# A change to a kernel

A Trainium2 kernel in Tile for eight cores. Each change is traced through the code before it is run; then its result is given, and at the end why.

## The inputs

From the reference program:

~~~python
D_MODEL = 1024
BATCH = 1
SEQ = 256
DEPTH = 2
DEC_BATCH = 1
DEC_SEQ = 256
PAST_LEN = 128
HA = 8
D_NOPE = 64
D_ROPE = 32
D_V = 64
D_CQ = 384
D_C = 256
ROPE_BASE = 10000.0
QB = 128
MLA_SCALE = (D_NOPE + D_ROPE) ** -0.5
HB = 8
KVB = 2
GQ = HB // KVB
HD = 64
WINDOW = 128
WB = 128
WIN_SCALE = HD ** -0.5
NUM_BUCKETS = 32
MAX_DIST = 128
N_GROUPS = 4
EPG = 8
N_EXPERTS = N_GROUPS * EPG
TOP_K = 2
D_EXPERT = 256
MOE_BLK = 256
SPLITS = [D_CQ, D_CQ + D_C, D_CQ + D_C + D_ROPE,
          D_CQ + D_C + D_ROPE + HB * HD,
          D_CQ + D_C + D_ROPE + HB * HD + KVB * HD,
          D_CQ + D_C + D_ROPE + HB * HD + 2 * KVB * HD,
          D_CQ + D_C + D_ROPE + HB * HD + 2 * KVB * HD + D_MODEL]
N_IN = SPLITS[-1] + D_MODEL
EPS = 1e-6
NEG = -1e30
kernel_name = 'hybrid_mla_wingqa_hiermoe_encoder'
_drawn_inputs = setup_float32
def setup_float32(seed: int = 0) -> dict:
    key = jax.random.key(0)
    ks = jax.random.split(key, 24)
    L, D, F, E = DEPTH, D_MODEL, D_EXPERT, N_EXPERTS
    def nrm(k, shape, scale):
        return jax.random.normal(k, shape, jnp.float32) * scale
    return {
        'x_prompt': nrm(ks[0], (BATCH, SEQ, D), 1.0),
        'x_sample': nrm(ks[1], (DEC_BATCH, DEC_SEQ, D), 1.0),
        'rel_bias': nrm(ks[2], (NUM_BUCKETS, HB), 0.5),
        'ln_mix': 1.0 + nrm(ks[3], (L, D), 0.02),
        'w_in': nrm(ks[4], (L, D, N_IN), D ** -0.5),
        'ln_cq': 1.0 + nrm(ks[5], (L, D_CQ), 0.02),
        'ln_ckv': 1.0 + nrm(ks[6], (L, D_C), 0.02),
        'w_uq': nrm(ks[7], (L, D_CQ, HA * (D_NOPE + D_ROPE)), D_CQ ** -0.5),
        'w_ukv': nrm(ks[8], (L, D_C, HA * (D_NOPE + D_V)), D_C ** -0.5),
        'w_oa': nrm(ks[9], (L, HA * D_V, D), (HA * D_V) ** -0.5),
        'sink': nrm(ks[10], (L, HB), 0.5),
        'w_ob': nrm(ks[11], (L, HB * HD, D), (HB * HD) ** -0.5),
        'w_out': nrm(ks[12], (L, D, D), D ** -0.5),
        'ln_ffn': 1.0 + nrm(ks[13], (L, D), 0.02),
        'w_gr': nrm(ks[14], (L, D, N_GROUPS), D ** -0.5),
        'b_gr': nrm(ks[15], (L, N_GROUPS), 0.01),
        'w_er': nrm(ks[16], (L, D, E), D ** -0.5),
        'b_er': nrm(ks[17], (L, E), 0.01),
        'w_gate': nrm(ks[18], (L, E, D, F), D ** -0.5),
        'w_up': nrm(ks[19], (L, E, D, F), D ** -0.5),
        'w_down': nrm(ks[20], (L, E, F, D), F ** -0.5),
        'ln_final': 1.0 + nrm(ks[21], (D,), 0.02),
    }
def setup_float32(seed=0):
    import zlib
    import numpy as np
    out = dict(_drawn_inputs(seed))
    spreads = {}
    factors = {'ln_mix': 3.139,
     'ln_cq': 4.628,
     'sink': 41.064,
     'b_gr': 11.657,
     'ln_final': 20.648,
     'b_er': 3.184}
    for name, (base, spread) in spreads.items():
        noise = np.random.default_rng([zlib.crc32(name.encode()), seed]).standard_normal(out[name].shape)
        drawn = base * np.exp(spread * noise) if base else spread * noise
        out[name] = __import__('jax').numpy.asarray(drawn.astype(out[name].dtype))
    for name, factor in factors.items():
        out[name] = (out[name] * factor).astype(out[name].dtype)
    return out
def setup_inputs():
    return {k: jnp.asarray(v).astype(jnp.bfloat16) for k, v in setup_float32(0).items()}
~~~

## The kernel

This version passes the check below. Parts that the changes do not touch are left out, as marked.

~~~python
import math
import numpy as np
import ml_dtypes
import concourse.bass as bass
import concourse.tile as tile
from concourse import mybir
from concourse.kernels.custom_comms.mesh import tile_mesh_allgather_device, tile_mesh_alltoall_device
BF = mybir.dt.bfloat16
HF = mybir.dt.float16
F32 = mybir.dt.float32
I32 = mybir.dt.int32
ALU = mybir.AluOpType
ACTF = mybir.ActivationFunctionType
AX = mybir.AxisListType
CORES = [list(range(8))]
ALLAX = ("core_a", "core_b", "hbm")
L = 2
EPS = 1e-6
MLA_SCALE = 96 ** -0.5
SLOT = 64
WIN = 4
BIG = 1024.0
NEG = -1e30
C_CQ, C_CKV, C_KR, C_QB, C_KB, C_VB, C_GA, C_GB = 0, 384, 640, 672, 1184, 1312, 1440, 2464
def input_shard_spec():
    return {
        "x_prompt": (None, ("core_b", "hbm"), None),
        "x_sample": (None, ("core_b", "hbm"), None),
        "w_gate": (None, ALLAX, None, None),
        "w_up": (None, ALLAX, None, None),
        "w_down": (None, ALLAX, None, None),
    }
def bc(ap, axis, n):
    shp = list(ap.shape)
    shp[axis] = n
    return ap.broadcast_to(shp)
def _bucket(rel):
    n = np.abs(rel)
    nf = np.maximum(n, 1).astype(np.float32)
    v = np.log(nf / np.float32(8)) / np.float32(math.log(16.0)) * np.float32(8)
    large = np.minimum(8 + v.astype(np.int32), 15)
    return np.where(rel > 0, 16, 0) + np.where(n < 8, n, large)
def _tables():
    rel = np.arange(-255, 257)
    oh = np.zeros((33, 512), np.float32)
    oh[_bucket(rel), np.arange(512)] = 8.0
    oh[:32][:, np.abs(rel) > 128] = 0.0
    oh[32] = np.where(np.abs(rel) > 128, NEG, 0.0)
    inv = np.float32(10000.0) ** (-np.arange(0, 32, 2, dtype=np.float32) / np.float32(32))
    ang = np.arange(256, dtype=np.float32)[:, None] * inv[None, :]
    cos, sin = np.cos(ang).astype(np.float32).T, np.sin(ang).astype(np.float32).T
    cs = np.zeros((4, 32, 2, 64), np.float32)
    for b in range(4):
        t = slice(64 * b, 64 * b + 64)
        cs[b, :16, 0] = cos[:, t]
        cs[b, 16:, 0] = cos[:, t]
# ... lines 57 to 61 left out
    idn = np.eye(128, dtype=np.float32)
    tri = np.triu(np.ones((64, 64), np.float32), 1)
    cst = np.zeros((128, 128 + 128 + 128 + 64), np.float32)
    cst[:, :128] = idn
    cst[:64, 128:192] = tri
    cst[:64, 192:256] = tri
    for i in range(2):
        cst[64 * i:64 * i + 64, 256 + 64 * i:320 + 64 * i] = np.eye(64)[::-1]
    cst[:, 384:448] = np.arange(64)[None] - BIG
    return oh, cs.reshape(128, 128), sel.reshape(128, 128), cst
def kernel(tc, ins, outs):
    nc = tc.nc
    PE, V, S, G, SY = nc.tensor, nc.vector, nc.scalar, nc.gpsimd, nc.sync
# ... lines 75 to 81 left out
    bias_d = nc.dram_tensor("bias_scratch", [8, 320], BF)
# ... lines 83 to 86 left out
    with ExitStack() as es:
        cpool = es.enter_context(tc.sbuf_pool(name="const", bufs=1))
        wpool = es.enter_context(tc.sbuf_pool(name="wd", bufs=1))
        mpool = es.enter_context(tc.sbuf_pool(name="wm", bufs=4))
        ap = es.enter_context(tc.sbuf_pool(name="act", bufs=1))
        pp = es.enter_context(tc.psum_pool(name="ps", bufs=7))
        fp_pool = es.enter_context(tc.psum_pool(name="psf", bufs=1))
        es.enter_context(tc.manual_schedule(engines={mybir.EngineType.PE, mybir.EngineType.Activation, mybir.EngineType.DVE}))
        inflight = []
        win_now = [WIN]
        SYNC = mybir.DependencyInfo(mybir.DependencyClass.Sync, mybir.DependencyReason.DATA)
        holds = {}
        def wload(out, in_, hold=None):
            d = SY.dma_start(out=out, in_=in_)
            w = win_now[0]
            if holds.get(hold):
                tc.add_manual_dep(d.ins, holds[hold].pop().name, SYNC, reason="exchange first")
            if len(inflight) >= w:
                tc.add_manual_dep(d.ins, inflight[-w].name, SYNC, reason="load window")
            inflight.append(d.ins)
        def bank(shape, dt=F32, name="bank"):
            return pp.tile(shape, dt, name=name, tag="bank")
        xa = ap.tile([64, 2, 1024], BF, name="xa", tag="t4", bufs=5)
        SY.dma_start(out=xa[:, 0, :], in_=ins["x_prompt"][0])
        SY.dma_start(out=xa[:, 1, :], in_=ins["x_sample"][0])
        rb = cpool.tile([33, 8], BF, name="rb")
        V.memset(rb[32:33, :], 1.0)
        oht = cpool.tile([33, 320], BF, name="oht")
        cst = cpool.tile([128, 384], HF, name="cst")
        S.dma_start(out=cst[:], in_=cst_d[:, :])
        sel = cpool.tile([64, 2, 64], BF, name="sel")
        S.dma_start(out=sel[:], in_=sel_d[bass.ds(ps4 * 64, 64), :].rearrange("p (a b) -> p a b", a=2))
        gv = cpool.tile([64, 128], BF, name="gv")
        V.memset(gv[:], 0.0)
        S.dma_start(out=gv[0:16, :], in_=ins["ln_mix"].rearrange("l (k p) -> (l k) p", p=128))
        G.dma_start(out=gv[16:22, :], in_=ins["ln_cq"].rearrange("l (k p) -> (l k) p", p=128))
        G.dma_start(out=gv[22:26, :], in_=ins["ln_ckv"].rearrange("l (k p) -> (l k) p", p=128))
        G.dma_start(out=rb[0:32, :], in_=ins["rel_bias"][:, :])
        G.dma_start(out=oht[:], in_=oh_d[:, bass.ds(192 - pb * 64, 320)])
        gv2 = cpool.tile([64, 128], BF, name="gv2")
        V.memset(gv2[:], 0.0)
        ones = cpool.tile([128, 128], BF, name="ones")
        V.memset(ones[:], 1.0)
        one32 = cpool.tile([128, 128], F32, name="one32")
        V.memset(one32[:], 1.0)
        mhalf = cpool.tile([128, 1], F32, name="mhalf")
        V.memset(mhalf[:], -0.5)
        warm = cpool.tile([128, 512], BF, name="warm")
        V.memset(warm[:], 0.0)
        wps = fp_pool.tile([128, 512], F32, name="wps")
        def fill(n):
            for _ in range(n):
                PE.matmul(wps[:], lhsT=warm[:, 0:128], rhs=warm[:], start=True, stop=True)
        cstb = cpool.tile([128, 128], BF, name="cstb")
        V.tensor_copy(cstb[:], cst[:, 0:128])
        identb = cstb[:]
        id32 = cpool.tile([128, 128], F32, name="id32")
        V.tensor_copy(id32[:], cst[:, 0:128])
        flipb = cpool.tile([128, 128], BF, name="flipb")
        V.tensor_copy(flipb[:], cst[:, 256:384])
        ident = cst[:, 0:128]
        tri2 = cst[0:64, 128:256]
        gain = cpool.tile([128, 2, 64], F32, name="gain")
        bias = cpool.tile([128, 4, 256], BF, name="bias")
        sink8 = cpool.tile([128, 2, 4], F32, name="sink8")
        browb = cpool.tile([128, 2, 36], F32, name="browb")
        fill(12)
        x = ap.tile([128, 8, 64], F32, name="x", tag="x", bufs=2)
        xps = bank([128, 8, 64])
        for k in range(8):
            for m in range(2):
                PE.matmul(xps[:, k, :], lhsT=xa[:, m, k * 128:(k + 1) * 128], rhs=sel[:, m, :], start=(m == 0), stop=(m == 1))
        gps = bank([128, 64], BF)
        PE.transpose(gps[:], gv[:], identb[0:64, 0:64])
        V.tensor_copy(gain[:, 0, :], gps[:])
        bsb = cpool.tile([8, 320], BF, name="bsb")
        def gained(src, K, g0, g1=0):
            xg = ap.tile([128, K, 64], F32, name="xg", tag="t2", bufs=3)
            V.tensor_tensor(xg[:], src, bc(gain[:, g1, g0:g0 + K].rearrange("p (k o) -> p k o", o=1), 2, 64), ALU.mult)
            return xg
        def mean_sq(terms, nfeat, M=64):
            ss = bank([M, 1])
            for i in range(M // 64):
                mmsum(ss[64 * i:64 * i + 64, :], [(t, one32[:, 0:1]) for t in terms])
            nt = ap.tile([M, 4], F32, name="nt", tag="nt", bufs=4)
            return ss, nt
        def diag(y, y2=None):
            dg = ap.tile([64, 64], F32, name="dg", tag="dg", bufs=2)
            if y2 is None:
                V.tensor_scalar(dg[:], id32[0:64, 0:64], y, None, ALU.mult)
            else:
                V.tensor_scalar(dg[:], id32[0:64, 0:64], y, y2, ALU.mult, ALU.mult)
            return dg
        def spread(dg):
            rs_ = bank([128, 1, 64])
            PE.matmul(rs_[:, 0, :], lhsT=one32[0:64, :], rhs=dg[:], start=True, stop=True)
            return rs_
        def mmsum(out, terms, first=True, last=True):
            for n, (a, b) in enumerate(terms):
                PE.matmul(out, lhsT=a, rhs=b, start=(first and n == 0), stop=(last and n == len(terms) - 1))
        keep = {}
        def load_mixer(l):
            win_now[0] = 4
            win = ins["w_in"][l].rearrange("(k p) n -> p k n", p=128)
            wz = wpool.tile([128, 8, 1440], BF, name="wz")
            for a, b, n in ((C_CKV, C_QB, 2), (C_KB, C_GA, 2), (0, C_CKV, 2), (C_QB, C_KB, 4)):
                for i in range(n):
                    c = slice(8 // n * i, 8 // n * (i + 1))
                    wload(out=wz[:, c, a:b], in_=win[:, c, a:b], hold="tokens")
                if l == 0 and a == C_KB:
                    cs = keep["cs"] = cpool.tile([128, 2, 64], F32, name="cs")
                    SY.dma_start(out=cs[96:128], in_=cs_d[bass.ds(pb * 32, 32), :].rearrange("p (a b) -> p a b", a=2))
                    SY.dma_start(out=cs[64:96], in_=cs_d[bass.ds(pb * 32, 32), :].rearrange("p (a b) -> p a b", a=2))
            wuq = wpool.tile([128, 3, 8, 128], BF, name="wuq")
            for i in range(3):
                wload(out=wuq[:, i, :, 0:96], in_=ins["w_uq"][l][128 * i:128 * i + 128, :].rearrange("p (h c) -> p h c", c=96))
            wukv = wpool.tile([128, 2, 1024], BF, name="wukv")
            for i in range(2):
                wload(out=wukv[:, i], in_=ins["w_ukv"][l][128 * i:128 * i + 128, :])
            if l == 0:
                sink = keep["sink"] = cpool.tile([128, 2, 4], BF, name="sink")
                for i in range(2):
                    SY.dma_start(
                        out=sink[64 * i:64 * i + 64],
                        in_=bc(ins["sink"][:, 4 * i:4 * i + 4].rearrange("(o l) h -> o l h", o=1), 0, 64),
                    )
            woa = wpool.tile([128, 4, 1024], BF, name="woa")
            wob = wpool.tile([128, 4, 1024], BF, name="wob")
            wout = wpool.tile([128, 8, 1024], BF, name="wout")
            wkr = wpool.tile([128, 8, 64], BF, name="wkr")
            wukT = wpool.tile([64, 2, 8, 128], BF, name="wukT")
            wgs = [mpool.tile([128, 6144], BF, name="wm") for _ in range(3)]
            wgv = [w[:].rearrange("p (k n) -> p k n", n=2048) for w in wgs]
            def load_gate(m):
                for k in range(8):
                    wload(out=wgv[k // 3][:, k % 3, 1024 * m:1024 * m + 1024], in_=win[:, k, C_GA + 1024 * m:C_GA + 1024 * m + 1024], hold="rows")
            def load_ob():
                for i in range(2):
                    wobv = ins["w_ob"][l][256 * i:256 * i + 256, :].rearrange("(j p) n -> p j n", p=64)
                    for j in range(2):
                        wload(out=wob[64 * i:64 * i + 64, 2 * j:2 * j + 2], in_=wobv[:, 2 * j:2 * j + 2])
            def load_oa():
                for i in range(4):
                    wload(out=woa[:, i], in_=ins["w_oa"][l][128 * i:128 * i + 128, :])
                for i in range(8):
                    wload(out=wout[:, i], in_=ins["w_out"][l][128 * i:128 * i + 128, :])
            if l:
                load_ob()
            def load_rest():
                if l == 0:
                    biasf = keep["biasf"] = ap.tile([128, 4, 256], BF, name="biasf", tag="t2", bufs=3)
# ... lines 238 to 250 left out
                if l == 0:
                    SY.dma_start(out=gv2[0:16, :], in_=ins["ln_ffn"].rearrange("l (k p) -> (l k) p", p=128))
                    SY.dma_start(out=gv2[16:24, :], in_=ins["ln_final"].rearrange("(k p) -> k p", p=128))
                    iota = keep["iota"] = cpool.tile([128, 64], HF, name="iota")
                    SY.dma_start(out=iota[:], in_=iota_d[:, :])
                    brow = keep["brow"] = cpool.tile([1, 2, 36], BF, name="brow")
                    wr = keep["wr"] = cpool.tile([128, 2, 8, 36], BF, name="wr")
                    for lz in range(L):
                        SY.dma_start(out=brow[:, lz, 0:4], in_=ins["b_gr"][lz:lz + 1, :])
                        SY.dma_start(out=brow[:, lz, 4:36], in_=ins["b_er"][lz:lz + 1, :])
                        SY.dma_start(out=wr[:, lz, :, 0:4], in_=ins["w_gr"][lz].rearrange("(k p) e -> p k e", p=128))
                        SY.dma_start(out=wr[:, lz, :, 4:36], in_=ins["w_er"][lz].rearrange("(k p) e -> p k e", p=128))
            return wz, wkr, wuq, wukv, wukT, woa, wob, wout, wgv, load_rest
        def load_experts(l):
            ew = []
            for e in range(4):
                wme = mpool.tile([128, 6144], BF, name="wm")
                wgu = wme[:, 0:4096].rearrange("p (k n) -> p k n", k=8)
                wdn = wme[:, 4096:6144].rearrange("p (k n) -> p k n", k=2)
                for i in range(2):
                    c = slice(4 * i, 4 * i + 4)
                    wload(out=wgu[:, c, 0:256], in_=ins["w_gate"][l, e].rearrange("(k p) n -> p k n", p=128)[:, c])
                    wload(out=wgu[:, c, 256:512], in_=ins["w_up"][l, e].rearrange("(k p) n -> p k n", p=128)[:, c])
                for i in range(2):
                    wload(out=wdn[:, i], in_=ins["w_down"][l, e][128 * i:128 * i + 128, :])
                ew.append((wgu, wdn))
            return ew
        def prepare(l):
            wz, wkr, wuq, wukv, wukT = wts[:5]
            V.tensor_copy(wkr[:, :, 0:32], wz[:, :, C_KR:C_KR + 32])
            V.tensor_copy(wkr[:, :, 32:48], wz[:, :, C_KR + 16:C_KR + 32])
            V.tensor_copy(wkr[:, :, 48:64], wz[:, :, C_KR:C_KR + 16])
        def prepare_heads(l):
            wz, wkr, wuq, wukv, wukT = wts[:5]
            for kt in range(3):
                V.tensor_copy(wuq[:, kt, :, 96:112], wuq[:, kt, :, 80:96])
                V.tensor_copy(wuq[:, kt, :, 112:128], wuq[:, kt, :, 64:80])
            for kt in range(2):
                tp = bank([64, 8, 128], BF)
                for hh in range(8):
                    PE.transpose(tp[:, hh, :], wukv[:, kt, 128 * hh:128 * hh + 64], identb)
                S.copy(wukT[:, kt], tp[:])
# ... lines 293 to 295 left out
        for l in range(L):
# ... lines 297 to 299 left out
            KB, VB, CK, KR = (0, 1, 4, 8) if full else (0, 1, 2, 4)
            NS = 9 if full else 5
            AD = F32 if full else HF
            hg = ap.tile([128, 8, 64], F32, name="xg", tag="t2", bufs=3)
            sq = ap.tile([128, 8, 64], F32, name="sq", tag="t2", bufs=3)
            sr = ap.tile([128, 2, 64], F32, name="sr", tag="sr")
            h = ap.tile([128, 8, 64], HF, name="h", tag="h", bufs=1)
# ... lines 307 to 322 left out
            if full:
                hl = ap.tile([128, 8, 64], HF, name="hl", tag="hl")
# ... lines 325 to 327 left out
            if l == 0:
                S.copy(x[:], xs[:])
                prepare(0)
            def split(dst, src, p=slice(0, 128)):
                if full:
                    S.copy(dst[0], src)
                    V.tensor_tensor(dst[1], src, dst[0], ALU.subtract)
                else:
                    S.copy(dst[0], src)
            def zmm(out, w):
                mmsum(out, [(w(k), hx[:, k, :]) for hx in hs for k in range(8)])
            kvs = ap.tile([128, NS, 64], HF, name="kvs", tag="kvs")
# ... lines 340 to 350 left out
            sqk = ap.tile([128, 2, 64], F32, name="sqk", tag="sqk")
            S.activation(sqk[:], ckv[:], ACTF.Square)
            ckg = ap.tile([128, 2, 64], F32, name="ckg", tag="ckg")
# ... lines 354 to 362 left out
            rbc = ap.tile([128, 1, 64], F32, name="rbc", tag="rbc")
            V.tensor_copy(rbc[:], rp[:])
            csr = ap.tile([128, 2, 64], F32, name="csr", tag="csr")
            V.tensor_tensor(csr[64:128], cs[64:128], bc(rbc[64:128], 1, 2), ALU.mult)
            krt = ap.tile([96, 2, 64], F32, name="krt", tag="krt")
# ... lines 368 to 379 left out
            kbz = ap.tile([128, 2, 64], F32, name="kbz", tag="kbz")
# ... lines 381 to 384 left out
            ckf = ap.tile([128, 2, 64], F32, name="ckf", tag="ckf")
# ... lines 386 to 388 left out
            kvall = ap.tile([128, 8, 64 * NS], HF, name="kvall", tag="s8", bufs=1)
# ... lines 390 to 393 left out
            if not full:
                hn = ap.tile([128, 8, 64], HF, name="hn", tag="htok")
                V.tensor_tensor(hn[:], hg[:], bc(rbc[:], 1, 8), ALU.mult)
            cqz = ap.tile([128, 3, 64], F32, name="cqz", tag="cqz")
            V.tensor_tensor(cqz[:], cq[:], bc(rbc[:], 1, 3), ALU.mult)
            cqg = ap.tile([128, 3, 64], F32, name="cqg", tag="cqg")
            cqh = ap.tile([128, 2, 3, 64], HF, name="cqh", tag="cqh")
# ... lines 401 to 403 left out
            sqq = ap.tile([128, 3, 64], F32, name="sqq", tag="sqq")
# ... lines 405 to 417 left out
            qbz = ap.tile([128, 4, 64], F32, name="qbz", tag="qbz")
            qbh = ap.tile([128, 2, 4, 64], HF, name="qbh", tag="qbh")
# ... lines 420 to 422 left out
            qn = ap.tile([128, 2, 8, 64], HF, name="qn", tag="qn")
            V.memset(qn[96:128, parts[-1]], 0.0)
            split((qn[0:64, 0], qn[0:64, 1]), qp[0:64])
            qr = ap.tile([96, 2, 8, 64], F32, name="qr", tag="t4", bufs=5)
# ... lines 427 to 438 left out
            kv = ap.tile([128, NS, 4, 64], HF, name="kv", tag="kv")
            for a, b in ((0, CK), (CK, NS)):
                V.tensor_copy(kv[:, a:b], kvv[:, a:b, bass.ds(ps4 * 4, 4), :])
            ql = ap.tile([128, 2, 2, 8, 64], HF, name="ql", tag="ql")
# ... lines 443 to 452 left out
            gt = ap.tile([128, 2, 8, 64], F32, name="gt", tag="t4", bufs=5)
            def gates(m):
                gp = bank([128, 8, 64])
                rhs = hs if full else [hn]
                for k in range(8):
                    for d in range(8):
                        for hx in rhs:
                            PE.matmul(gp[:, d, :], lhsT=wgv[k // 3][:, k % 3, 1024 * m + 128 * d:1024 * m + 128 * d + 128], rhs=hx[:, k, :], start=(k == 0 and d == 0 and hx is rhs[0]), stop=(k == 7 and d == 7 and hx is rhs[-1]))
                return gp
            def gated(m, gp):
                if full:
                    V.tensor_tensor(gt[:, m], gp[:], bc(rbc[:], 1, 8), ALU.mult)
                    S.activation(gt[:, m], gt[:, m], ACTF.Tanh, scale=0.5)
                else:
                    S.activation(gt[:, m], gp[:], ACTF.Tanh, scale=0.5)
# ... lines 468 to 475 left out
            g0 = gates(0)
            def kvf(sl, p=slice(0, 128)):
                return kv[p, sl].rearrange("p r t -> p (r t)")
            gated(0, g0)
# ... lines 480 to 509 left out
            Pb = ap.tile([128, 2, 4, 256], AD, name="P", tag="r8", bufs=1)
            class Soft:
                def __init__(s, br):
                    s.br = br
                    s.P = Pb[:, br]
                    s.mx = ap.tile([128, 4], F32, name="mx", tag="mx", bufs=2)
                    s.nm = ap.tile([128, 4], F32, name="nm", tag="nm", bufs=2)
                    s.den = ap.tile([128, 4], F32, name="den", tag="den", bufs=2)
                    s.dgp = ap.tile([128, 4, 128], AD, name="dgp", tag="t2", bufs=3)
                def half(s, jp):
                    c = slice(2 * jp, 2 * jp + 2)
                    scale = 0.125 if s.br else sca
                    V.tensor_reduce(s.mx[:, c], sps[s.br][jp][:], AX.X, ALU.max)
                    if s.br:
                        V.tensor_tensor(s.mx[:, c], s.mx[:, c], sink8[:, l, c], ALU.max)
                        V.tensor_scalar(s.nm[:, c], s.mx[:, c], -0.125, None, ALU.mult)
                    else:
                        V.tensor_scalar(s.nm[:, c], s.mx[:, c], sca, -1.0, ALU.mult, ALU.mult)
                    for j in (2 * jp, 2 * jp + 1):
                        S.activation(s.P[:, j, :], sps[s.br][jp][:, j % 2, :], ACTF.Exp, bias=s.nm[:, j:j + 1], scale=scale, accum_out=s.den[:, j:j + 1])
                def sinks(s):
                    s.ds = ap.tile([128, 4], F32, name="ds_", tag="ds_")
                    V.tensor_tensor(s.ds[:], sink8[:, l, :], s.mx[:], ALU.subtract)
                    S.activation(s.ds[:], s.ds[:], ACTF.Exp, scale=0.125)
                def norm(s):
                    if s.br:
                        V.tensor_tensor(s.den[:], s.den[:], s.ds[:], ALU.add)
                    V.reciprocal(s.den[:], s.den[:])
                    for j in range(4):
                        V.tensor_scalar(s.dgp[:, j, :], id32[:] if full else ident, s.den[:, j:j + 1], None, ALU.mult)
                def turn(s):
                    PT = ap.tile([128, 2, 2, 4, 128], HF, name="PT", tag="t4", bufs=5)
# ... lines 542 to 552 left out
            mt = ap.tile([128, 2, 8, 64], F32, name="mt", tag="t4", bufs=5)
            def weigh(br, PT):
                op = bank([128, 4, 64])
                for j in range(4):
                    for i in range(2):
                        hh = 2 * j + i
                        c = slice(64 * i, 64 * i + 64)
                        mmsum(op[c, j, :], [(va[:, q, kt, hh * 64:hh * 64 + 64] if br == 0 else vb[:, q, kt, c], PT[:, u, kt, j, c]) for q, u in (((0, 0), (1, 0), (0, 1)) if full else ((0, 0),)) for kt in range(2)])
                o = ap.tile([128, 2, 4, 64], HF, name="o", tag="o", bufs=2)
                split((o[:, 0], o[:, 1]), op[:])
                return o
            parts_ = parts
            def project(m, w, o, np_):
                for p in range(np_):
                    n = 8 // np_
                    yp = bank([128, n, 64])
                    for d in range(n):
                        dd = 128 * (p * n + d)
                        mmsum(yp[:, d, :], [(w[:, j, dd:dd + 128], o[:, q, j, :]) for q in parts_ for j in range(4)])
                    c = slice(p * n, p * n + n)
                    V.scalar_tensor_tensor(mt[:, m, c], gt[:, m, c], 1.0, yp[:], ALU.add, ALU.mult)
            sb, sa = Soft(1), Soft(0)
            sb.half(0)
# ... lines 576 to 578 left out
            vb = ap.tile([128, 2, 2, 128], HF, name="vb", tag="vb")
# ... lines 580 to 582 left out
            va = ap.tile([128, 2, 2, 512], HF, name="va", tag="t4", bufs=5)
# ... lines 584 to 586 left out
            else:
                V.tensor_copy(va[:, 0, 0], vps[0][:])
                S.copy(va[:, 0, 1], vps[1][:])
            g1 = gates(1)
            PTb = sb.turn()
# ... lines 592 to 598 left out
            mg = ap.tile([128, 2, 8, 64], HF, name="mg", tag="mg")
            xo = [bank([128, 4, 64]) for _ in range(2)]
            if l == 0:
                gps = bank([128, 64], BF)
                PE.transpose(gps[:], gv2[:], identb[0:64, 0:64])
                V.tensor_copy(gain[:, 1, :], gps[:])
                bps2 = bank([128, 2, 36])
                PE.matmul(bps2[:], lhsT=ones[0:1, :], rhs=brow[:], start=True, stop=True)
                V.tensor_copy(browb[:], bps2[:])
            for n, c in enumerate(halves):
                if full:
                    mgt = ap.tile([128, 4, 64], F32, name="mgt", tag="qbz")
                    V.tensor_tensor(mgt[:], mt[:, 0, c], mt[:, 1, c], ALU.add)
                    split((mg[:, 0, c], mg[:, 1, c]), mgt[:])
                else:
                    V.tensor_tensor(mg[:, 0, c], mt[:, 0, c], mt[:, 1, c], ALU.add)
                for q in parts:
                    for d in range(8):
                        for k in range(c.start, c.stop):
                            PE.matmul(xo[d // 4][:, d % 4, :], lhsT=wout[:, k, 128 * d:128 * d + 128], rhs=mg[:, q, k, :], start=(n == 0 and q == 0 and d % 4 == 0 and k == 0), stop=(n == 1 and q == parts[-1] and d % 4 == 3 and k == 7))
            fill(6)
            x1 = ap.tile([128, 8, 64], F32, name="x1", tag="x", bufs=2)
            def token_major(produce, src, g0, low=False):
                f = ap.tile([128, 8, 64], F32, name="xg", tag="t2", bufs=3)
                sq = ap.tile([128, 8, 64], BF, name="sqb", tag="ql")
                hi = ap.tile([128, 8, 64], HF, name="h2", tag="h", bufs=1)
                htp = bank([128, 4, 128], HF)
                ss = bank([128, 1])
                for n in range(2):
                    c = slice(4 * n, 4 * n + 4)
                    produce(n, c)
                    V.tensor_tensor(f[:, c], src[:, c], bc(gain[:, 1, g0 + 4 * n:g0 + 4 * n + 4].rearrange("p (k o) -> p k o", o=1), 2, 64), ALU.mult)
                    S.copy(hi[:, c], f[:, c])
                    S.activation(sq[:, c], src[:, c], ACTF.Square)
                    for k in range(4):
                        PE.transpose(htp[64 * n:64 * n + 64, k, :], hi[:, 4 * n + k, :], ident)
                lo = None
                if low:
                    lo = ap.tile([128, 8, 64], HF, name="h2l", tag="hl")
                    V.tensor_tensor(lo[:], f[:], hi[:], ALU.subtract)
                for i in range(2):
                    mmsum(ss[64 * i:64 * i + 64, :], [(sq[:, k, :], ones[:, 0:1]) for k in range(8)])
                sv = ap.tile([128, 2], F32, name="sv", tag="sv")
                V.tensor_scalar(sv[:, 0:1], ss[:], 1.0 / 1024, EPS, ALU.mult, ALU.add)
                ry = sv[:, 1:2]
                G.tensor_tensor(ry, sv[:, 0:1], mhalf[:], ALU.pow)
                return htp, hi, lo, ry
            def scaled(htp, ry, dt_):
                tok = ap.tile([128, 512], dt_, name="tok", tag="htok")
                return tok, lambda c: V.tensor_scalar(tok[:, 256 * c:256 * c + 256], htp[:, 2 * c:2 * c + 2, :].rearrange("p k c -> p (k c)"), ry, None, ALU.mult)
            def mixed(n, c):
                V.scalar_tensor_tensor(x1[:, c], xo[n][:], 0.5, x[:, c], ALU.mult, ALU.add)
            htp, h2, h2l, ry = token_major(mixed, x1, 8 * l, low=True)
            htok, scale = scaled(htp, ry, HF)
            scale(0)
            h2all = ap.tile([128, 2, 8, 256], HF, name="h2all", tag="r8", bufs=1)
            def gather_tokens(c):
                tile_mesh_allgather_device(tc, h2all[:, c], htok[:, 256 * c:256 * c + 256], "R p f -> S p R f", replica_groups=CORES, stream="mn"[c])
            gather_tokens(0)
            lg = bank([128, 36])
            for i in range(2):
                mmsum(lg[64 * i:64 * i + 64, :], [(hx[:, k, :], wr[:, l, k, :]) for hx in (h2, h2l) for k in range(8)])
            fill(13)
            lgs = ap.tile([128, 36], F32, name="lgs", tag="lgs")
            V.scalar_tensor_tensor(lgs[:], lg[:], ry, browb[:, l, :], ALU.mult, ALU.add)
            st = ap.tile([128, 16], F32, name="st", tag="st")
            m8 = ap.tile([128, 8], F32, name="m8", tag="m8")
            gm = ap.tile([128, 4], F32, name="gm", tag="gm")
            em = ap.tile([128, 32], F32, name="em", tag="em")
            pe_ = ap.tile([128, 32], F32, name="pe_", tag="pe_")
            ge = ap.tile([128, 4], F32, name="ge", tag="ge")
            V.tensor_reduce(st[:, 0:1], lgs[:, 0:4], AX.X, ALU.max)
            V.tensor_scalar(gm[:], lgs[:, 0:4], st[:, 0:1], NEG, ALU.is_lt, ALU.mult)
            V.tensor_scalar(st[:, 1:2], st[:, 0:1], -1.0, None, ALU.mult)
            S.activation(ge[:], lgs[:, 0:4], ACTF.Exp, bias=st[:, 1:2], accum_out=st[:, 2:3])
            V.tensor_tensor(em[:].rearrange("p (g e) -> p g e", g=4), lgs[:, 4:36].rearrange("p (g e) -> p g e", g=4), bc(gm[:].rearrange("p (g o) -> p g o", o=1), 2, 8), ALU.add)
            V.max(m8[:], em[:])
            V.tensor_scalar(st[:, 3:4], m8[:, 0:1], -1.0, None, ALU.mult)
            S.activation(pe_[:], em[:], ACTF.Exp, bias=st[:, 3:4])
            gt_ = ap.tile([128, 32], F32, name="gt_", tag="gt_")
            V.scalar_tensor_tensor(gt_[:], em[:], m8[:, 1:2], pe_[:], ALU.is_ge, ALU.mult, accum_out=st[:, 4:5])
            V.tensor_tensor(st[:, 5:6], st[:, 4:5], st[:, 2:3], ALU.mult)
            V.reciprocal(st[:, 6:7], st[:, 5:6])
            gout = ap.tile([128, 8, 4], F32, name="gout", tag="gout")
            V.tensor_scalar(gout[:].rearrange("p r e -> p (r e)"), gt_[:], st[:, 6:7], None, ALU.mult)
            gin = ap.tile([128, 8, 4], F32, name="gin", tag="gin")
            tile_mesh_alltoall_device(tc, gin[:], gout[:], replica_groups=CORES, stream="g")
            scale(1)
            gather_tokens(1)
            mask = ap.tile([128, 8, 4], HF, name="mask", tag="mask")
            V.tensor_scalar(mask[:], gin[:], 0.0, None, ALU.is_gt)
            gb = ap.tile([128, 8, 4], HF, name="gb", tag="gb")
            V.tensor_scalar(gb[:], gin[:], 0.5, None, ALU.mult)
            pos = bank([128, 8, 4])
            PE.matmul(pos[:], lhsT=tri2, rhs=mask[0:64], start=True, stop=False)
            for sft in range(1, 8):
                PE.matmul(pos[:, sft:8, :], lhsT=ones[0:64, :], rhs=mask[0:64, 0:8 - sft, :], start=False, stop=(sft == 7))
            posm = ap.tile([128, 8, 4], HF, name="posm", tag="posm")
            V.scalar_tensor_tensor(posm[:], mask[:], -BIG, pos[:], ALU.mult, ALU.add)
            fill(5)
            oh = ap.tile([128, 8, 4, 64], HF, name="oh", tag="t4", bufs=5)
            for r in range(0, 8, 2):
                ohi = V.tensor_tensor(
                    oh[:, r:r + 2].rearrange("p r e s -> p (r e) s"),
                    bc(posm[:, r:r + 2].rearrange("p r (e o) -> p (r e) o", o=1), 2, 64),
                    bc(iota[:].rearrange("p (o s) -> p o s", o=1), 1, 8),
                    ALU.is_equal,
                )
            xe = ap.tile([128, 8, 256], HF, name="xe", tag="t4", bufs=5)
            xg = [[bank([128, 2, 256]) for _ in range(2)] for _ in range(2)]
            for kk in range(2):
                for r in range(8):
                    for k2 in range(2):
                        for hf in range(2):
                            q = slice(64 * hf, 64 * hf + 64)
                            PE.matmul(xg[kk][hf][:, k2, :], lhsT=h2all[q, kk, r, 128 * k2:128 * k2 + 128], rhs=oh[q, r].rearrange("p e s -> p (e s)"), start=(r == 0 and k2 == 0), stop=(r == 7 and k2 == 1))
                d = V.tensor_copy(xe[:, 2 * kk:2 * kk + 2, :], xg[kk][0][:])
                if l == 0 and kk == 0:
                    holds["tokens"] = [d.ins] * WIN
                S.copy(xe[:, 4 + 2 * kk:4 + 2 * kk + 2, :], xg[kk][1][:])
            hms = []
            for e in range(4):
                wgu, wdn = ew[e]
                if e % 2 == 0:
                    hm = ap.tile([128, 2, 2, 64], HF, name="hm", tag="hm", bufs=2)
                    hms.append(hm)
                fp = bank([128, 4, 64])
                for f in range(4):
                    mmsum(fp[:, f, :], [(wgu[:, k, 128 * f:128 * f + 128], xe[:, k, 64 * e:64 * e + 64]) for k in (0, 1, 4, 5, 2, 3, 6, 7)])
                th = ap.tile([128, 2, 64], F32, name="th", tag="th", bufs=2)
                S.activation(th[:], fp[:, 0:2, :], ACTF.Tanh, scale=0.5)
                V.scalar_tensor_tensor(th[:], th[:], 1.0, fp[:, 0:2, :], ALU.add, ALU.mult)
                V.tensor_tensor(hms[-1][:, e % 2], th[:], fp[:, 2:4, :], ALU.mult)
            gsl = bank([128, 2, 2])
            otp = bank([128, 2, 8, 64], HF)
            for pr in range(2):
                mmsum(gsl[:, pr, :], [(oh[0:64, r, 2 * pr:2 * pr + 2, :].rearrange("p e s -> p (e s)"), gb[0:64, r, 2 * pr:2 * pr + 2]) for r in range(8)])
            gsb = ap.tile([128, 2], F32, name="gsb", tag="gsb")
            V.tensor_copy(gsb[0:64, :], gsl[0:64, :, 0])
            V.tensor_copy(gsb[64:128, :], gsl[64:128, :, 1])
            for pr in range(2):
                for r in range(8):
                    PE.transpose(otp[:, pr, r, :], oh[0:64, r, 2 * pr:2 * pr + 2, :].rearrange("p e s -> p (e s)"), ident[0:64, 0:64])
            ohT = ap.tile([128, 2, 512], HF, name="ohT", tag="t2", bufs=3)
            V.tensor_copy(ohT[:], otp[:].rearrange("p a r t -> p a (r t)"))
            y = ap.tile([128, 2, 1024], HF, name="y", tag="t4", bufs=5)
            def down(c, pr):
                yp = bank([128, 512])
                for f in range(2):
                    for i in range(2):
                        PE.matmul(yp[64 * i:64 * i + 64, :], lhsT=hms[pr][:, i, f, :], rhs=ew[2 * pr + i][1][:, f, 512 * c:512 * c + 512], start=(f == 0), stop=(f == 1))
                if pr:
                    S.activation(y[:, pr, 512 * c:512 * c + 512], yp[:], ACTF.Copy, scale=gsb[:, pr:pr + 1])
                else:
                    V.tensor_scalar(y[:, pr, 512 * c:512 * c + 512], yp[:], gsb[:, pr:pr + 1], None, ALU.mult)
            mrs = []
            msb = ap.tile([128, 2, 8, 4, 64], HF, name="msb", tag="s8", bufs=1)
            mrb = ap.tile([128, 2, 8, 256], HF, name="mrb", tag="r8", bufs=1)
            def combine(c):
                ms = msb[:, c]
                for d in range(4):
                    cp = bank([128, 8, 64])
                    dd = 128 * (4 * c + d)
                    mmsum(cp[:], [(y[:, pr, dd:dd + 128], ohT[:, pr, :]) for pr in range(2)])
                    if d % 2:
                        S.copy(ms[:, :, d, :], cp[:])
                    else:
                        V.tensor_copy(ms[:, :, d, :], cp[:])
                mr = mrb[:, c]
                tile_mesh_alltoall_device(tc, mr, ms.rearrange("p r k t -> p r (k t)"), replica_groups=CORES, stream="mg"[c])
                mrs.append(mr)
            down(0, 0)
            down(0, 1)
            down(1, 0)
            combine(0)
            down(1, 1)
            combine(1)
            if l + 1 < L:
                wts = load_mixer(l + 1)
                prepare(l + 1)
            fill(8)
            x2 = ap.tile([128, 8, 64], F32, name="x2", tag="x", bufs=2)
            def summed(c, cc, x1=x1, x2=x2, mrs=mrs):
                rs = bank([128, 4, 64])
                mmsum(rs[:].rearrange("p k t -> p (k t)"), [(ident, mrs[c][:, r, :]) for r in range(8)])
                d = V.tensor_tensor(x2[:, cc], rs[:], x1[:, cc], ALU.add)
                if c == 0:
                    holds["rows"] = [d.ins] * WIN
            if l + 1 < L:
                for c in range(2):
                    summed(c, slice(4 * c, 4 * c + 4))
                wts[-1]()
                ew = load_experts(l + 1)
            x = xs = x2
        htp, _, _, ry = token_major(summed, x, 16)
        ft, scale = scaled(htp, ry, BF)
        falls = ap.tile([128, 2, 8, 256], BF, name="fall", tag="s8", bufs=1)
# ... lines 796 to 804 left out
~~~

## The check

Each version is built for the chip and then run in the instruction-level simulator with its race detector on. The run must end, and the outputs must be finite and agree with the reference within bounds. A version can fail by a data race, a semaphore race, a deadlock, NaN or inf, wrong values, a read of memory that it has not written, or a refusal by the build. The simulator fills memory that was never written with NaN and refuses most reads of bytes that still belong to an earlier tile. Tile gives a tile its slot at its first write; tiles of one tag take their slots in the order in which the code first writes them, while other ready work may be reordered; a deadlock over slots is found when the kernel is built. The race detector takes semaphore waits and drains, with what follows from them, as order. Queue order serves between TensorE's matmuls and transposes, except in the row-tile case below; on another engine it does not order a compute instruction's write after an earlier compute instruction's read, whatever the distance. It also counts as data races, when nothing orders them, two engines on one PSUM bank and 32-partition quadrant, reads included; two matmuls from different row tiles of one tiling mode into one bank and quadrant; and two Pool instructions in which different Q7 cores both read or both write the same 16 partitions, the cores being counted from each operand's start partition. A wait on an engine's compute instruction covers its earlier compute instructions. Most reads of SBUF or PSUM bytes last written under another tensor's name are refused, padding included.

## Change 1, to the kernel above

~~~diff
--- before.py
+++ after.py
@@ -13,6 +13,7 @@
 ACTF = mybir.ActivationFunctionType
 AX = mybir.AxisListType
 CORES = [list(range(8))]
+ENG = (mybir.EngineType.PE, mybir.EngineType.Activation, mybir.EngineType.DVE)
 ALLAX = ("core_a", "core_b", "hbm")
 L = 2
 EPS = 1e-6
@@ -137,6 +138,9 @@
         def fill(n):
             for _ in range(n):
                 PE.matmul(wps[:], lhsT=warm[:, 0:128], rhs=warm[:], start=True, stop=True)
+        thr = cpool.tile([1, 7], F32, name="thr")
+        for i in range(7):
+            V.memset(thr[:, i:i + 1], float(SLOT * (i + 1)))
         cstb = cpool.tile([128, 128], BF, name="cstb")
         V.tensor_copy(cstb[:], cst[:, 0:128])
         identb = cstb[:]
@@ -693,56 +697,52 @@
             PE.matmul(pos[:], lhsT=tri2, rhs=mask[0:64], start=True, stop=False)
             for sft in range(1, 8):
                 PE.matmul(pos[:, sft:8, :], lhsT=ones[0:64, :], rhs=mask[0:64, 0:8 - sft, :], start=False, stop=(sft == 7))
+            cnt = bank([1, 8, 4])
+            PE.matmul(cnt[:], lhsT=ones[0:64, 0:1], rhs=mask[0:64], start=True, stop=True)
             posm = ap.tile([128, 8, 4], HF, name="posm", tag="posm")
             V.scalar_tensor_tensor(posm[:], mask[:], -BIG, pos[:], ALU.mult, ALU.add)
             fill(5)
-            oh = ap.tile([128, 8, 4, 64], HF, name="oh", tag="t4", bufs=5)
-            for r in range(0, 8, 2):
-                ohi = V.tensor_tensor(
-                    oh[:, r:r + 2].rearrange("p r e s -> p (r e) s"),
-                    bc(posm[:, r:r + 2].rearrange("p r (e o) -> p (r e) o", o=1), 2, 64),
-                    bc(iota[:].rearrange("p (o s) -> p o s", o=1), 1, 8),
-                    ALU.is_equal,
-                )
-            xe = ap.tile([128, 8, 256], HF, name="xe", tag="t4", bufs=5)
-            xg = [[bank([128, 2, 256]) for _ in range(2)] for _ in range(2)]
-            for kk in range(2):
-                for r in range(8):
-                    for k2 in range(2):
-                        for hf in range(2):
-                            q = slice(64 * hf, 64 * hf + 64)
-                            PE.matmul(xg[kk][hf][:, k2, :], lhsT=h2all[q, kk, r, 128 * k2:128 * k2 + 128], rhs=oh[q, r].rearrange("p e s -> p (e s)"), start=(r == 0 and k2 == 0), stop=(r == 7 and k2 == 1))
-                d = V.tensor_copy(xe[:, 2 * kk:2 * kk + 2, :], xg[kk][0][:])
-                if l == 0 and kk == 0:
-                    holds["tokens"] = [d.ins] * WIN
-                S.copy(xe[:, 4 + 2 * kk:4 + 2 * kk + 2, :], xg[kk][1][:])
-            hms = []
-            for e in range(4):
+            def one_hots(oh, posm):
+                for r in range(0, 8, 2):
+                    V.tensor_tensor(
+                        oh[:, r:r + 2].rearrange("p r e s -> p (r e) s"),
+                        bc(posm[:, r:r + 2].rearrange("p r (e o) -> p (r e) o", o=1), 2, 64),
+                        bc(iota[:].rearrange("p (o s) -> p o s", o=1), 1, 8),
+                        ALU.is_equal,
+                    )
+            def pick(xe, oh, note=False, h2all=h2all):
+                xg = [[bank([128, 2, 256]) for _ in range(2)] for _ in range(2)]
+                for kk in range(2):
+                    for r in range(8):
+                        for k2 in range(2):
+                            for hf in range(2):
+                                q = slice(64 * hf, 64 * hf + 64)
+                                PE.matmul(xg[kk][hf][:, k2, :], lhsT=h2all[q, kk, r, 128 * k2:128 * k2 + 128], rhs=oh[q, r].rearrange("p e s -> p (e s)"), start=(r == 0 and k2 == 0), stop=(r == 7 and k2 == 1))
+                    d = V.tensor_copy(xe[:, 2 * kk:2 * kk + 2, :], xg[kk][0][:])
+                    if note and kk == 0:
+                        holds["tokens"] = [d.ins] * WIN
+                    S.copy(xe[:, 4 + 2 * kk:4 + 2 * kk + 2, :], xg[kk][1][:])
+            def hidden(e, xe, hm, ew=ew):
                 wgu, wdn = ew[e]
-                if e % 2 == 0:
-                    hm = ap.tile([128, 2, 2, 64], HF, name="hm", tag="hm", bufs=2)
-                    hms.append(hm)
                 fp = bank([128, 4, 64])
                 for f in range(4):
                     mmsum(fp[:, f, :], [(wgu[:, k, 128 * f:128 * f + 128], xe[:, k, 64 * e:64 * e + 64]) for k in (0, 1, 4, 5, 2, 3, 6, 7)])
                 th = ap.tile([128, 2, 64], F32, name="th", tag="th", bufs=2)
                 S.activation(th[:], fp[:, 0:2, :], ACTF.Tanh, scale=0.5)
                 V.scalar_tensor_tensor(th[:], th[:], 1.0, fp[:, 0:2, :], ALU.add, ALU.mult)
-                V.tensor_tensor(hms[-1][:, e % 2], th[:], fp[:, 2:4, :], ALU.mult)
-            gsl = bank([128, 2, 2])
-            otp = bank([128, 2, 8, 64], HF)
-            for pr in range(2):
-                mmsum(gsl[:, pr, :], [(oh[0:64, r, 2 * pr:2 * pr + 2, :].rearrange("p e s -> p (e s)"), gb[0:64, r, 2 * pr:2 * pr + 2]) for r in range(8)])
-            gsb = ap.tile([128, 2], F32, name="gsb", tag="gsb")
-            V.tensor_copy(gsb[0:64, :], gsl[0:64, :, 0])
-            V.tensor_copy(gsb[64:128, :], gsl[64:128, :, 1])
-            for pr in range(2):
-                for r in range(8):
-                    PE.transpose(otp[:, pr, r, :], oh[0:64, r, 2 * pr:2 * pr + 2, :].rearrange("p e s -> p (e s)"), ident[0:64, 0:64])
-            ohT = ap.tile([128, 2, 512], HF, name="ohT", tag="t2", bufs=3)
-            V.tensor_copy(ohT[:], otp[:].rearrange("p a r t -> p a (r t)"))
-            y = ap.tile([128, 2, 1024], HF, name="y", tag="t4", bufs=5)
-            def down(c, pr):
+                V.tensor_tensor(hm, th[:], fp[:, 2:4, :], ALU.mult)
+            def slots(gsb, ohT, oh, gb=gb):
+                gsl = bank([128, 2, 2])
+                otp = bank([128, 2, 8, 64], HF)
+                for pr in range(2):
+                    mmsum(gsl[:, pr, :], [(oh[0:64, r, 2 * pr:2 * pr + 2, :].rearrange("p e s -> p (e s)"), gb[0:64, r, 2 * pr:2 * pr + 2]) for r in range(8)])
+                V.tensor_copy(gsb[0:64, :], gsl[0:64, :, 0])
+                V.tensor_copy(gsb[64:128, :], gsl[64:128, :, 1])
+                for pr in range(2):
+                    for r in range(8):
+                        PE.transpose(otp[:, pr, r, :], oh[0:64, r, 2 * pr:2 * pr + 2, :].rearrange("p e s -> p (e s)"), ident[0:64, 0:64])
+                V.tensor_copy(ohT[:], otp[:].rearrange("p a r t -> p a (r t)"))
+            def down(y, hms, gsb, c, pr, ew=ew):
                 yp = bank([128, 512])
                 for f in range(2):
                     for i in range(2):
@@ -751,9 +751,57 @@
                     S.activation(y[:, pr, 512 * c:512 * c + 512], yp[:], ACTF.Copy, scale=gsb[:, pr:pr + 1])
                 else:
                     V.tensor_scalar(y[:, pr, 512 * c:512 * c + 512], yp[:], gsb[:, pr:pr + 1], None, ALU.mult)
+            oh = ap.tile([128, 8, 4, 64], HF, name="oh", tag="t4", bufs=5)
+            one_hots(oh, posm)
+            xe = ap.tile([128, 8, 256], HF, name="xe", tag="t4", bufs=5)
+            pick(xe, oh, note=(l == 0))
+            c4 = ap.tile([1, 16], F32, name="c4", tag="c4")
+            V.tensor_reduce(c4[:, 0:4], cnt[:].rearrange("p r e -> p e r"), AX.X, ALU.add)
+            V.tensor_reduce(c4[:, 4:5], c4[:, 0:4], AX.X, ALU.max)
+            V.tensor_scalar(c4[:, 8:15], thr[:], c4[:, 4:5], None, ALU.is_lt, ALU.add, accum_out=c4[:, 5:6])
+            extra_i = ap.tile([1, 1], I32, name="extra_i", tag="extra_i")
+            V.tensor_copy(extra_i[:], c4[:, 5:6])
+            hms = []
+            for e in range(4):
+                if e % 2 == 0:
+                    hms.append(ap.tile([128, 2, 2, 64], HF, name="hm", tag="hm", bufs=2))
+                hidden(e, xe, hms[-1][:, e % 2])
+            gsb = ap.tile([128, 2], F32, name="gsb", tag="gsb")
+            ohT = ap.tile([128, 2, 512], HF, name="ohT", tag="t2", bufs=3)
+            slots(gsb, ohT, oh)
+            extra = nc.values_load(extra_i[0:1, 0:1], engines=ENG, min_val=0, max_val=7, skip_runtime_bounds_check_because="a sum of seven comparisons")
+            y = ap.tile([128, 2, 1024], HF, name="y", tag="t4", bufs=5)
             mrs = []
             msb = ap.tile([128, 2, 8, 4, 64], HF, name="msb", tag="s8", bufs=1)
             mrb = ap.tile([128, 2, 8, 256], HF, name="mrb", tag="r8", bufs=1)
+            def overflow(c, posm=posm, msb=msb):
+                with tc.If(extra > 0, preferred_fallthrough_block=False):
+                    p2 = ap.tile([128, 8, 4], HF, name="p2", tag="p2")
+                    V.tensor_copy(p2[:], posm[:])
+                    oh = ap.tile([128, 8, 4, 64], HF, name="oh", tag="t4", bufs=5)
+                    xe = ap.tile([128, 8, 256], HF, name="xe", tag="t4", bufs=5)
+                    y = ap.tile([128, 2, 1024], HF, name="y", tag="t4", bufs=5)
+                    hmo = ap.tile([128, 2, 2, 2, 64], HF, name="hmo", tag="h", bufs=1)
+                    gsb = ap.tile([128, 2], F32, name="gso", tag="gso")
+                    ohT = ap.tile([128, 2, 512], HF, name="ohT", tag="t2", bufs=3)
+                    def again():
+                        V.tensor_scalar(p2[:], p2[:], -float(SLOT), None, ALU.add)
+                        one_hots(oh, p2)
+                        pick(xe, oh)
+                        for e in range(4):
+                            hidden(e, xe, hmo[:, e // 2, e % 2])
+                        slots(gsb, ohT, oh)
+                        for pr in range(2):
+                            down(y, (hmo[:, 0], hmo[:, 1]), gsb, c, pr)
+                        for d in range(4):
+                            cp = bank([128, 8, 64])
+                            dd = 128 * (4 * c + d)
+                            mmsum(cp[:], [(y[:, pr, dd:dd + 128], ohT[:, pr, :]) for pr in range(2)])
+                            V.tensor_tensor(msb[:, c, :, d, :], cp[:], msb[:, c, :, d, :], ALU.add)
+                    again()
+                    for n in range(1, 512 // SLOT - 1):
+                        with tc.If(extra > n, preferred_fallthrough_block=False):
+                            again()
             def combine(c):
                 ms = msb[:, c]
                 for d in range(4):
@@ -764,14 +812,15 @@
                         S.copy(ms[:, :, d, :], cp[:])
                     else:
                         V.tensor_copy(ms[:, :, d, :], cp[:])
+                overflow(c)
                 mr = mrb[:, c]
                 tile_mesh_alltoall_device(tc, mr, ms.rearrange("p r k t -> p r (k t)"), replica_groups=CORES, stream="mg"[c])
                 mrs.append(mr)
-            down(0, 0)
-            down(0, 1)
-            down(1, 0)
+            down(y, hms, gsb, 0, 0)
+            down(y, hms, gsb, 0, 1)
+            down(y, hms, gsb, 1, 0)
             combine(0)
-            down(1, 1)
+            down(y, hms, gsb, 1, 1)
             combine(1)
             if l + 1 < L:
                 wts = load_mixer(l + 1)
~~~

### Trace

1. The hunks, in order.
- `ENG` is a tuple of PE, Activation and DVE.
- `thr` is a const tile [1,7] F32, filled by seven memsets with 64..448.
- `cnt` is a new tile of tag "bank" (7 buffers), written by one matmul with K=64 and M=1.
- One-hot building, token picking, expert hidden layers, slot transposes and down projection become `one_hots`, `pick`, `hidden`, `slots`, `down`.
- The main pass is rebuilt from these. New are `c4` [1,16] F32, `extra_i` [1,1] I32 and a register load `extra` on the three engines.
- `overflow(c)` is a conditional block with nested conditionals. It touches `p2`, three tiles of tag t4 (5 buffers), `hmo` on tag "h" (1), `gso`, `ohT` on t2 (3), banks, and `msb` in place.
- `combine(c)` calls `overflow(c)` before its all-to-all. The four `down` calls gain arguments.

2. Helper rewrite. In `pick`, the loops over kk, r, k2 and hf keep their operands, and `note=(l == 0)` with `kk == 0` records the same copy in `holds["tokens"]`. In `hidden`, e=0 writes `hms[0][:, 0]`, e=1 `hms[0][:, 1]`, e=3 `hms[1][:, 1]`, matching the old `hms[-1][:, e % 2]`. `h2all`, `ew` and `gb` are bound as defaults inside the layer loop, so layer 1 gets its own. The main path computes what it did before.

3. The count. `mask[0:64]` is [64,8,4], 64 tokens for each of eight source cores. `cnt` gives one row of 32 sums. The rearrangement `p r e -> p e r` and an add over X give four totals in `c4[:, 0:4]`, then a max in column 4. Is bf16 `ones` against fp16 `mask` new? The matmuls into `pos` already pair those types. The sums are integers up to 512, exact in fp32.

4. The threshold. `V.tensor_scalar(c4[:, 8:15], thr[:], c4[:, 4:5], None, ALU.is_lt, ALU.add, accum_out=c4[:, 5:6])` counts thresholds below the maximum. Max 64 gives 0; 65 gives 1; 512 gives 7. This reads the second operation as the accumulator's reduction; the Trainium skill allows an accumulator output on this instruction but does not give the call's argument rule. `thr` is fully written, columns 0..6, and columns 8..14 are seven. Column 5 is written before `V.tensor_copy(extra_i[:], c4[:, 5:6])`. Columns 6, 7 and 15 have no reader.

5. Same-engine hazards in that chain. Column 4 is produced by VectorE and read by the next VectorE instruction as a pointer scalar. The Trainium skill's VectorE page warns that such a read goes stale without a semaphore. These are ordinary tile accesses, so the read-after-write is tracked and waited on. All operands start at partition 0, so no quadrant mismatch arises.

6. Banks in the main pass. `pos`, `cnt` and four `xg` make six live. `cnt` is read by the reduce after the `pick` copies on VectorE. The first `fp` can take the seventh slot or the one freed by `pos`, and `cnt` is freed by an instruction needing only `cnt`. No cycle. `cnt` owns its bank, so TensorE and VectorE meet there only through the tracked dependency.

7. Arithmetic of an extra trip. A masked token holds pos − 1024, and `iota` holds s − 1024. After k subtractions of 64 (`-float(SLOT)`), positions 64k..64k+63 fall on −1024..−961. Magnitudes stay below 2048, where fp16 holds integers exactly. Unmasked tokens start at 0 or above and drop to −448 at lowest, so they never match. Trips: one plain `again()`, then `range(1, 512 // SLOT - 1)` is 1..6, seven in all, which matches the threshold maximum of 7.

8. Shapes in the conditional. `hmo[:, e // 2, e % 2]` is [128,2,64], as `hidden` writes. `down` reads `hms[pr][:, i, f, :]` on `hmo[:, 0]`, which has [128,2,2,64]. It writes columns 512c..512c+511 of `y`; the matmuls read dd = 128(4c+d), inside that half. `msb[:, c, :, d, :]` has already been written by `combine` for all d before `overflow(c)`. `hmo` is 512 fp16 values, 1024 bytes, equal to the `h` tile.

9. Does t4 run out? The order is oh, xe, y, then oh', xe', y', then oh'', xe'', y''. The main `y` lives until the cp matmuls of `combine(1)`. During `overflow(0)` the main `y` plus three are live, four of five; main `oh` was last read in `slots` and main `xe` in `hidden`. In `overflow(1)` the primed three are done and main `y` has been read. For t2, the main `ohT` plus one inner `ohT` fit in three. Tag "h" has one slot, and `h2` is last read by the router matmuls and the `h2l` subtraction, long before.

10. Does r8 close a cycle? Tag r8 has one slot and holds `h2all`, then `mrb`. `h2all` was last read in the single gather; now `pick` inside `overflow(1)` reads it. `mrb` is first written by the all-to-all of `combine(0)`, placed in code before `overflow(1)`. So that exchange waits for the release of `h2all`, after the second conditional.
The reverse direction: `overflow(1)` needs `posm`, `h2all`, `ew`, `gb`, `iota`, `ident`, `extra` and `msb[:, 1]`. None comes from the first exchange. `down(1,1)` and the cp matmuls of `combine(1)` read `y` and `ohT` only. The first consumer of `mrb` is `summed`, after both.
The exchange reads `msb[:, 0]` while later writes go to `msb[:, 1]`, as before. No printed dependency returns from `overflow(1)` to the exchange, so the exchange is delayed and not blocked for ever.

11. Could the conditional itself force the exchange first? A conditional is scheduled as one unit without interleaving, which does not say that everything earlier in the code precedes it. The manual order covers only PE, Activation and DVE; other ready work may move. If the exchange places an instruction on one of these three, or the builder treats the conditional as a boundary for all earlier work, the cycle closes at build. Neither is printed, so this stays the main residual risk.

12. Across cores. A core taking the branch may be late, but no collective stands inside it. A peer needs only that core's own local work to finish, so differing branch choices cannot interlock the exchanges.

13. Engines inside the block: matmuls and transposes on PE, `S.copy` and `S.activation` on ScalarE, the rest on VectorE. These equal `ENG`, the engines that load the register. There is no GpSimd, no DMA, and so no PSUM access by GpSimd. `extra_i` is written before `nc.values_load`.

14. Branch not taken. Everything the inner tiles would carry is read only inside the block, and `msb` keeps the plain values. Nothing unwritten escapes. Branch taken: the first `again()` writes `oh`, `xe`, `hmo`, `gsb`, `ohT` and half of `y` before each is read, and nested trips start from a written `p2`.

15. Space: the additions are a few small tiles on new tags; the larger ones share existing tags. The total cannot be formed from the printed lines.

16. Forecast. No certain fault appears. The riskiest new access is the read of `h2all` in `overflow(1)` against `mrb` on the single r8 slot; it closes because the first reader of `mrb` is `mmsum` in `summed`, after both conditionals. The version most likely passes, with a build deadlock on that slot as the chief alternative.

Verdict before the run: it passes the check (chance of passing: 56 in 100).

### Result

The version passed the check.

## Why change 1 passed

A near version deadlocked:

~~~text
concourse.bass_interp.DeadlockException: Deadlock detected!
Tile mrb_2053 (needed by I-4170, InstRemoteDMABroadcastHostgenTriggerAnt from custom_comms/mesh.py::135) is waiting for a slot of tag 'r8' of pool 'act' (bufs=1); all of that tag's slots are held by h2all_1660.
Tile oh_2092 (needed by I-2088, BassTileConditionalBlock from kernel.py::778) is waiting for a slot of tag 't4' of pool 'act' (bufs=5); only 1 of that tag's slots is held (by y_2051), but this control-flow block can't start until as many are free as its body uses.
If the tiles on a line above must be live at the same time, raise bufs= for their tag or give some of them another tag.
[cut]
~~~

From that version to this one:

~~~diff
--- before.py
+++ after.py
@@ -779,29 +779,28 @@
                     p2 = ap.tile([128, 8, 4], HF, name="p2", tag="p2")
                     V.tensor_copy(p2[:], posm[:])
-                    again(c, p2, msb)
+                    oh = ap.tile([128, 8, 4, 64], HF, name="oh", tag="t4", bufs=5)
+                    xe = ap.tile([128, 8, 256], HF, name="xe", tag="t4", bufs=5)
+                    y = ap.tile([128, 2, 1024], HF, name="y", tag="t4", bufs=5)
+                    hmo = ap.tile([128, 2, 2, 2, 64], HF, name="hmo", tag="h", bufs=1)
+                    gsb = ap.tile([128, 2], F32, name="gso", tag="gso")
+                    ohT = ap.tile([128, 2, 512], HF, name="ohT", tag="t2", bufs=3)
+                    def again():
+                        V.tensor_scalar(p2[:], p2[:], -float(SLOT), None, ALU.add)
+                        one_hots(oh, p2)
+                        pick(xe, oh)
+                        for e in range(4):
+                            hidden(e, xe, hmo[:, e // 2, e % 2])
+                        slots(gsb, ohT, oh)
+                        for pr in range(2):
+                            down(y, (hmo[:, 0], hmo[:, 1]), gsb, c, pr)
+                        for d in range(4):
+                            cp = bank([128, 8, 64])
+                            dd = 128 * (4 * c + d)
+                            mmsum(cp[:], [(y[:, pr, dd:dd + 128], ohT[:, pr, :]) for pr in range(2)])
+                            V.tensor_tensor(msb[:, c, :, d, :], cp[:], msb[:, c, :, d, :], ALU.add)
+                    again()
                     for n in range(1, 512 // SLOT - 1):
                         with tc.If(extra > n, preferred_fallthrough_block=False):
-                            again(c, p2, msb)
-            def again(c, p2, msb):
-                V.tensor_scalar(p2[:], p2[:], -float(SLOT), None, ALU.add)
-                oh = ap.tile([128, 8, 4, 64], HF, name="oh", tag="t4", bufs=5)
-                one_hots(oh, p2)
-                xe = ap.tile([128, 8, 256], HF, name="xe", tag="t4", bufs=5)
-                pick(xe, oh)
-                hmo = ap.tile([128, 2, 2, 2, 64], HF, name="hmo", tag="h", bufs=1)
-                hm = [hmo[:, 0], hmo[:, 1]]
-                for e in range(4):
-                    hidden(e, xe, hm[e // 2][:, e % 2])
-                gsb = ap.tile([128, 2], F32, name="gso", tag="gso")
-                ohT = ap.tile([128, 2, 512], HF, name="ohT", tag="t2", bufs=3)
-                slots(gsb, ohT, oh)
-                y = ap.tile([128, 2, 1024], HF, name="y", tag="t4", bufs=5)
-                for pr in range(2):
-                    down(y, hm, gsb, c, pr)
-                for d in range(4):
-                    cp = bank([128, 8, 64])
-                    dd = 128 * (4 * c + d)
-                    mmsum(cp[:], [(y[:, pr, dd:dd + 128], ohT[:, pr, :]) for pr in range(2)])
-                    V.tensor_tensor(msb[:, c, :, d, :], cp[:], msb[:, c, :, d, :], ALU.add)
+                            again()
             def combine(c):
                 ms = msb[:, c]
~~~

The weakest place is the conditional block of `overflow`. The near version's message says that such a block "can't start until as many are free as its body uses" for a tag. There `again` called `ap.tile` for `oh`, `xe` and `y` itself and was called once plainly and six times in nested conditionals, so the body named 7 × 3 = 21 tiles of tag t4. The tag has five slots and "only 1 of that tag's slots is held (by y_2051)", so the block could not start although four were free. How the builder counts the nested arms is not printed; that the count exceeded four is what the message implies.

The passing version creates `oh`, `xe`, `y`, `hmo`, `gsb` and `ohT` once, before `def again():`, and every trip rewrites them. The body then needs three t4 slots beside the main `y`, four of five.

The message's first line, `mrb` waiting for the r8 slot "held by h2all_1660", is likely a consequence: the blocked conditional holds `pick`, which reads `h2all`. In the passing version the exchange of `combine(0)` likewise waits for that slot until the reads of `overflow(1)` end, and the block reads nothing of `mrb`, so the wait ends. The deciding rule comes from the message.

On a chip. No chip run of this version is shown, and a pass in the simulator leaves that open.

The trace in hindsight. Step 9 decided it: main `y` plus three inner tiles are "four of five". It counted live tiles; the message adds that the whole block's need must be free before it starts, and three against four free still holds. Step 10 reached the r8 wait and closed it rightly.

False: step 6, "`pos`, `cnt` and four `xg` make six live". `posm` reads `pos` before `one_hots` and `pick`, so at most `cnt` and four `xg`, five, need be live by the copies; its conclusion stands. Also false: step 10's "read `y` and `ohT` only". The cp matmuls do, but `down(1,1)` reads `hms`, `gsb` and the down weights of `ew`, and writes `y`. None of these comes from the first exchange, so that step's conclusion stands too. Step 9's "oh'', xe'', y''" for `overflow(1)` is consistent, one set per call.

Step 11 left open whether the conditional forces the exchange first; the pass settles that this closed no cycle here. Step 4 partly guessed the accumulator's reduction; no printed value tests it directly.

To carry over. When a conditional block with nested repeats is added in Tile, count, for each tag of which a tile from outside stays live across the block, the tiles that the whole body creates, repeats included, against the slots free at its start, and check that no tile held by its reads blocks something the block itself needs.
